# A change to a kernel

A Trainium2 kernel in Tile for eight cores. Each change is traced through the code before it is run; then its result is given, and at the end why.

## The reference

~~~python
import math
import jax, jax.numpy as jnp
from jax import lax
import numpy as np
D_MODEL = 1024
BATCH = 1
SEQ = 1024
DEPTH = 2
N_A = max(1, DEPTH // 2)
N_B = DEPTH - N_A
D_CONV = D_MODEL
CONV_K = 3
N_HEADS = 16
HEAD_DIM = D_MODEL // N_HEADS
D_ATTN = N_HEADS * HEAD_DIM
Q_BLOCK = 128
EPS = 1e-6
kernel_name = "yoco_shortconv_stickbreaking_adaln"
def rmsnorm(x, g):
    xf = x.astype(jnp.float32)
    y = xf * lax.rsqrt(jnp.mean(xf * xf, axis=-1, keepdims=True) + EPS)
    return (y * g.astype(jnp.float32)).astype(x.dtype)
def modulation(c, w, b, n):
    m = jax.nn.silu(c) @ w + b
    return jnp.split(m, n, axis=-1)
def modulated_norm(x, g, shift, scale):
    return rmsnorm(x, g) * (1.0 + scale[:, None, :]) + shift[:, None, :]
def causal_dwconv(u, w):
    return lax.conv_general_dilated(
        u, w[:, None, :].astype(u.dtype), window_strides=(1,),
        padding=[(CONV_K - 1, 0)], dimension_numbers=("NWC", "WIO", "NWC"),
        feature_group_count=u.shape[-1])
def short_conv_layer(x, c, mod_w, mod_b, norm_g, w_in, conv_w, w_out):
    shift, scale, gate = modulation(c, mod_w, mod_b, 3)
    h = modulated_norm(x, norm_g, shift, scale)
    proj = h @ w_in
    b_gate, c_gate, u, z = jnp.split(proj, 4, axis=-1)
    y = b_gate * causal_dwconv(c_gate * u, conv_w)
    y = y * jax.nn.silu(z)
    return x + gate[:, None, :] * (y @ w_out)
def stick_breaking_attention(q, k, v):
    seq = q.shape[2]
    inv_sqrt_d = 1.0 / math.sqrt(q.shape[-1])
    outs = []
    for i in range(seq // Q_BLOCK):
        q0 = i * Q_BLOCK
        kend = q0 + Q_BLOCK
        qb = q[:, :, q0:kend].astype(jnp.float32)
        kb = k[:, :, :kend].astype(jnp.float32)
        vb = v[:, :, :kend]
        z = jnp.einsum('bhqd,bhkd->bhqk', qb, kb) * inv_sqrt_d
        qpos = q0 + jnp.arange(Q_BLOCK)[:, None]
        kpos = jnp.arange(kend)[None, :]
        mask = kpos < qpos
        log_beta = jax.nn.log_sigmoid(z)
        log_1m_beta = jnp.where(mask, log_beta - z, 0.0)
        suffix = lax.cumsum(log_1m_beta, axis=3, reverse=True) - log_1m_beta
        a = jnp.where(mask, jnp.exp(log_beta + suffix), 0.0)
        outs.append(jnp.einsum('bhqk,bhkd->bhqd', a.astype(vb.dtype), vb))
    return jnp.concatenate(outs, axis=2)
def split_heads(t):
    b, s, _ = t.shape
    return t.reshape(b, s, N_HEADS, HEAD_DIM).transpose(0, 2, 1, 3)
def stick_breaking_layer(x, c, k, v, mod_w, mod_b, norm_g, w_qz, w_out):
    shift, scale, gate = modulation(c, mod_w, mod_b, 3)
    h = modulated_norm(x, norm_g, shift, scale)
    proj = h @ w_qz
    q, z = jnp.split(proj, 2, axis=-1)
    o = stick_breaking_attention(split_heads(q), k, v)
    b, _, s, _ = o.shape
    o = o.transpose(0, 2, 1, 3).reshape(b, s, D_ATTN)
    o = o * jax.nn.silu(z)
    return x + gate[:, None, :] * (o @ w_out)
def setup_float32(seed: int = 0) -> dict:
    key = jax.random.key(0)
    ks = jax.random.split(key, 20)
    D = D_MODEL
    nrm = lambda k, shape, s: jax.random.normal(k, shape, jnp.float32) * s
    return {
        "x": nrm(ks[0], (BATCH, SEQ, D), 1.0),
        "c": nrm(ks[1], (BATCH, D), 1.0),
        "a_mod_w": nrm(ks[2], (N_A, D, 3 * D), 0.02),
        "a_mod_b": nrm(ks[3], (N_A, 3 * D), 0.01),
        "a_norm_g": 1.0 + nrm(ks[4], (N_A, D), 0.02),
        "a_w_in": nrm(ks[5], (N_A, D, 4 * D_CONV), D ** -0.5),
        "a_conv_w": nrm(ks[6], (N_A, CONV_K, D_CONV), CONV_K ** -0.5),
        "a_w_out": nrm(ks[7], (N_A, D_CONV, D), D_CONV ** -0.5),
        "kv_mod_w": nrm(ks[8], (D, 2 * D), 0.02),
        "kv_mod_b": nrm(ks[9], (2 * D,), 0.01),
        "kv_norm_g": 1.0 + nrm(ks[10], (D,), 0.02),
        "w_kv": nrm(ks[11], (D, 2 * D_ATTN), D ** -0.5),
        "b_mod_w": nrm(ks[12], (N_B, D, 3 * D), 0.02),
        "b_mod_b": nrm(ks[13], (N_B, 3 * D), 0.01),
        "b_norm_g": 1.0 + nrm(ks[14], (N_B, D), 0.02),
        "b_w_qz": nrm(ks[15], (N_B, D, 2 * D_ATTN), D ** -0.5),
        "b_w_out": nrm(ks[16], (N_B, D_ATTN, D), D_ATTN ** -0.5),
        "final_norm_g": 1.0 + nrm(ks[17], (D,), 0.02),
    }
def reference_float32(x, c, a_mod_w, a_mod_b, a_norm_g, a_w_in, a_conv_w, a_w_out,
              kv_mod_w, kv_mod_b, kv_norm_g, w_kv,
              b_mod_w, b_mod_b, b_norm_g, b_w_qz, b_w_out, final_norm_g):
    k = v = None
    for layer in range(DEPTH):
        if layer < N_A:
            x = short_conv_layer(x, c, a_mod_w[layer], a_mod_b[layer], a_norm_g[layer],
                                 a_w_in[layer], a_conv_w[layer], a_w_out[layer])
        else:
            if layer == N_A:
                kv_shift, kv_scale = modulation(c, kv_mod_w, kv_mod_b, 2)
                hkv = modulated_norm(x, kv_norm_g, kv_shift, kv_scale)
                k_flat, v_flat = jnp.split(hkv @ w_kv, 2, axis=-1)
                k, v = split_heads(k_flat), split_heads(v_flat)
            j = layer - N_A
            x = stick_breaking_layer(x, c, k, v, b_mod_w[j], b_mod_b[j], b_norm_g[j],
                                     b_w_qz[j], b_w_out[j])
    return rmsnorm(x, final_norm_g)
_drawn_inputs = setup_float32
def setup_float32(seed=0):
    import zlib
    import numpy as np
    out = dict(_drawn_inputs(seed))
    spreads = {}
    factors = {'a_mod_b': 3.91,
     'a_norm_g': 3.72,
     'kv_mod_b': 8.0,
     'kv_norm_g': 8.0,
     'b_mod_b': 8.0,
     'b_norm_g': 8.0,
     'final_norm_g': 2.885}
    for name, (base, spread) in spreads.items():
        noise = np.random.default_rng([zlib.crc32(name.encode()), seed]).standard_normal(out[name].shape)
        drawn = base * np.exp(spread * noise) if base else spread * noise
        out[name] = __import__('jax').numpy.asarray(drawn.astype(out[name].dtype))
    for name, factor in factors.items():
        out[name] = (out[name] * factor).astype(out[name].dtype)
    return out
def setup_inputs():
    return {k: jnp.asarray(v).astype(jnp.bfloat16) for k, v in setup_float32(0).items()}
def reference(**inputs):
    out = reference_float32(**{k: v.astype(jnp.float32) for k, v in inputs.items()})
    return jax.tree.map(lambda v: v.astype(jnp.bfloat16), out)
~~~

## The kernel

This version passes the check below.

~~~python
from concourse import mybir, bass
AF = mybir.ActivationFunctionType
OP = mybir.AluOpType
AX = mybir.AxisListType
bf = mybir.dt.bfloat16
f16 = mybir.dt.float16
f32 = mybir.dt.float32
RG = [list(range(8))]
EPS = 1e-6
def input_shard_spec():
    ax = ("core_a", "core_b", "hbm")
    return {
        "a_mod_w": (None, None, ax),
        "a_mod_b": (None, ax),
        "kv_mod_w": (None, ax),
        "kv_mod_b": (ax,),
        "b_mod_w": (None, None, ax),
        "b_mod_b": (None, ax),
    }
def kernel(tc, ins, outs):
    nc = tc.nc
    ins = {k: t[tuple(slice(None) for _ in t.shape)] for k, t in ins.items()}
    PS = bass.MemoryType.PSUM
    with (
        tc.tile_pool(name="sb", bufs=1) as sb,
        tc.tile_pool(name="wk", bufs=2) as wk,
        tc.tile_pool(name="pbig", bufs=2, space=PS) as pbig,
        tc.tile_pool(name="pt", bufs=2, space=PS) as pt,
        tc.tile_pool(name="pm", bufs=1, space=PS) as pmm,
        tc.manual_schedule(),
    ):
        x = ins["x"][0]
        out = outs[0][0]
        queue = []
        def bulk(dst, src, depth=4):
            d = nc.sync.dma_start(out=dst, in_=src)
            if len(queue) >= depth:
                tc.add_manual_dep(
                    d.ins, queue[-depth].ins.name,
                    mybir.DependencyInfo(mybir.DependencyClass.Sync, mybir.DependencyReason.DATA),
                    reason="bounds the transfers in flight",
                )
            queue.append(d)
            return d
        def rows8(ap):
            return ap.rearrange("(a b) -> a b", b=128)
        def kxn(ap):
            return ap.rearrange("(a p) c -> p a c", p=128)
        warm0 = sb.tile([1, 1], f32, name="warm0")
        nc.vector.memset(warm0[:], 0.0)
        idle = sb.tile([128, 512], bf, name="idle")
        nc.vector.memset(idle[:], 0.0)
        vid = nc.vector.partition_id()
        nc.scalar.activation(warm0[:], warm0[:], AF.Silu)
        vecs = sb.tile([16, 128], bf, name="vecs")
        vecs2 = sb.tile([16, 128], bf, name="vecs2")
        nc.scalar.dma_start(out=vecs[0:8, :], in_=rows8(ins["c"][0]))
        bmoda = sb.tile([1, 384], bf, name="bmoda")
        nc.scalar.dma_start(out=bmoda[:], in_=ins["a_mod_b"])
        nc.scalar.dma_start(out=vecs[8:16, :], in_=rows8(ins["a_norm_g"][0]))
        wam = sb.tile([128, 8, 384], bf, name="wam", tag="s6")
        amw = kxn(ins["a_mod_w"][0])
        for k0, k1 in ((0, 3), (3, 6), (6, 8)):
            bulk(wam[:, k0:k1], amw[:, k0:k1])
        pid = nc.sync.partition_id()
        hh = (pid >> 2).with_bounds(min_val=0, max_val=1)
        g4 = (pid & 3).with_bounds(min_val=0, max_val=3)
        xtt = sb.tile([128, 4, 1024], bf, name="xtt", tag="s8x")
        xh = sb.tile([4, 1024], bf, name="xh")
        def load_x(s, j):
            bulk(xtt[:, 2 * s + j, :], x[bass.ds(hh * 256 + (512 * s + 128 * j), 128), :])
        wins = [sb.tile([128, 8, 2, 256], bf, name=f"win{i}", tag=("s8a", "s8b")[i]) for i in range(2)]
        winv = ins["a_w_in"][0].rearrange("(a p) (g c) -> p a g c", p=128, g=4)
        def load_win(i, j):
            src = (2, 1, 3, 0)[2 * i + j]
            for k0 in (0, 4):
                bulk(wins[i][:, k0:k0 + 4, j], winv[:, k0:k0 + 4, src, bass.ds(g4 * 256, 256)])
        load_x(0, 0)
        load_x(0, 1)
        load_win(0, 0)
        load_win(0, 1)
        load_x(1, 0)
        load_x(1, 1)
        nc.sync.dma_start(out=xh[0:2, :], in_=x[bass.ds(hh * 254, 2), :])
        nc.sync.dma_start(out=xh[2:4, :], in_=x[bass.ds(hh * 256 + 510, 2), :])
        cwr = sb.tile([3, 256], bf, name="cwr")
        nc.sync.dma_start(out=cwr[:], in_=ins["a_conv_w"][0][:, bass.ds(g4 * 256, 256)])
        load_win(1, 0)
        load_win(1, 1)
        wkm = sb.tile([128, 8, 640], bf, name="wkm")
        kmw = kxn(ins["kv_mod_w"])
        bmw = kxn(ins["b_mod_w"][0])
        xo = sb.tile([128, 1024], bf, name="xo")
        for s in range(4):
            nc.sync.dma_start(out=xo[32 * s:32 * s + 32, :], in_=x[bass.ds(pid * 32 + 256 * s, 32), :])
        nc.sync.dma_start(out=vecs2[0:8, :], in_=rows8(ins["kv_norm_g"]))
        nc.sync.dma_start(out=vecs2[8:16, :], in_=rows8(ins["b_norm_g"][0]))
        bmodb = sb.tile([1, 640], bf, name="bmodb")
        nc.sync.dma_start(out=bmodb[:, 0:256], in_=ins["kv_mod_b"].unsqueeze(0))
        nc.sync.dma_start(out=bmodb[:, 256:640], in_=ins["b_mod_b"])
        wao = sb.tile([128, 8, 1024], bf, name="wao", tag="s16")
        aow = kxn(ins["a_w_out"][0])
        def load_wao(o0, o1):
            for o in range(o0, o1):
                for k0 in (0, 4):
                    bulk(wao[:, k0:k0 + 4, o * 256:(o + 1) * 256], aow[:, k0:k0 + 4, o * 256:(o + 1) * 256], 3 if o > 1 else 4)
        load_wao(0, 2)
        for k0 in (0, 4):
            bulk(wkm[:, k0:k0 + 4, 0:256], kmw[:, k0:k0 + 4], 3)
        for k0, k1 in ((0, 3), (3, 6), (6, 8)):
            bulk(wkm[:, k0:k1, 256:640], bmw[:, k0:k1], 3)
        load_wao(2, 4)
        wp = sb.tile([128, 8, 4, 128], bf, name="wp")
        wqv = ins["b_w_qz"][0].rearrange("(a p) (g c) -> p a g c", p=128, g=2)
        wkv = ins["w_kv"].rearrange("(a p) (g c) -> p a g c", p=128, g=2)
        for g in (2, 0, 3, 1):
            v = wqv[:, :, g] if g < 2 else wkv[:, :, g - 2]
            for k0 in (0, 4):
                bulk(wp[:, k0:k0 + 4, g], v[:, k0:k0 + 4, bass.ds(pid * 128, 128)], 2)
        wbo = sb.tile([128, 8, 1024], bf, name="wbo")
        gfin = sb.tile([128, 256], bf, name="gfin")
        for c in range(4):
            nc.sync.dma_start(
                out=gfin[c * 32:(c + 1) * 32, :],
                in_=ins["final_norm_g"][c * 256:(c + 1) * 256].unsqueeze(0).broadcast_to([32, 256]),
            )
        ident = sb.tile([128, 128], bf, name="ident")
        nc.gpsimd.memset(ident[:], 0.0)
        nc.gpsimd.affine_select(
            out=ident[:], in_=ident[:], compare_op=OP.not_equal, fill=1.0, base=0,
            pattern=[[-1, 128]], channel_multiplier=1,
        )
        identh = sb.tile([128, 128], f16, name="identh")
        nc.gpsimd.tensor_copy(identh[:], ident[:])
        mneg = sb.tile([128, 128], bf, name="mneg")
        nc.gpsimd.memset(mneg[:], 0.0)
        nc.gpsimd.affine_select(
            out=mneg[:], in_=mneg[:], compare_op=OP.is_ge, fill=-1e30, base=-1,
            pattern=[[-1, 128]], channel_multiplier=1,
        )
        mhalf = sb.tile([128, 1], f32, name="mhalf")
        nc.gpsimd.memset(mhalf[:], -0.5)
        ones = sb.tile([128, 128], f32, name="ones")
        nc.gpsimd.memset(ones[:], 1.0)
        onesq = sb.tile([128, 128], bf, name="onesq")
        nc.gpsimd.memset(onesq[:], 1.0)
        onesb = sb.tile([128, 2], bf, name="onesb")
        nc.gpsimd.memset(onesb[:, 0:1], 1.0)
        nc.gpsimd.memset(onesb[:, 1:2], 0.0)
        zero1 = sb.tile([128, 1], f32, name="zero1")
        nc.gpsimd.memset(zero1[:], 0.0)
        quad = sb.tile([128, 4, 32], f32, name="quad")
        nc.gpsimd.tensor_tensor(quad[:, 0], ident[:, 0:32], ident[:, 32:64], OP.add)
        nc.gpsimd.tensor_tensor(quad[:, 1], ident[:, 64:96], ident[:, 96:128], OP.add)
        nc.gpsimd.tensor_tensor(quad[:, 0], quad[:, 0], quad[:, 1], OP.add)
        for c in range(1, 4):
            nc.gpsimd.tensor_copy(quad[:, c], quad[:, 0])
        def keep_warm(n):
            ps = pmm.tile([128, 512], f32, name="mm")
            for _ in range(n):
                nc.tensor.matmul(ps[:], ident[:], idle[:], start=True, stop=True)
        flags = sb.tile([128, 8], f32, name="flags")
        nc.gpsimd.memset(flags[:, 0:4], 0.0)
        nc.gpsimd.memset(flags[:, 4:8], 1.0)
        def rstd_of(ssq, n, name):
            ms = wk.tile([n, 1], f32, name=f"ms{name}")
            nc.vector.tensor_scalar(ms[:], ssq, 1.0 / 1024, EPS, op0=OP.mult, op1=OP.add)
            r = wk.tile([n, 1], f32, name=f"r{name}")
            nc.gpsimd.tensor_tensor(r[:], ms[:], mhalf[0:n, :], OP.pow)
            return r
        def hilo(src, shape, name):
            hl = sb.tile([*shape, 2], bf, name=name)
            nc.vector.tensor_copy(hl[..., 0], src)
            nc.vector.tensor_tensor(hl[..., 1], src, hl[..., 0], OP.subtract)
            return hl
        def interleave(*gens):
            gens = list(gens)
            while gens:
                gens = [g for g in gens if next(g, g) is not g]
        def opened(dsts):
            cm = tc.collective(replica_groups=RG, shared_outs=dsts, sems=len(dsts))
            cc = cm.__enter__()
            left = [len(dsts)]
            def sender(k):
                def send(src, **pattern):
                    inc = cc.remote_dma_broadcast_einops(dsts[k], src, remote_sem=cc.sems[k], **pattern)
                    cc.wait_inc(cc.sems[k], inc, acquire=[dsts[k]])
                    left[0] -= 1
                    if not left[0]:
                        cm.__exit__(None, None, None)
                return send
            return [sender(k) for k in range(len(dsts))]
        yrs = [sb.tile([128, 8, 2, 32], bf, name=f"yr{h}") for h in range(2)]
        xall = [sb.tile([128, 8, 8, 64], bf, name=f"xall{h}") for h in range(2)]
        modall = [sb.tile([128, 8, n], f32, name=f"modall{n}") for n in (3, 5)]
        send_mod1, send_mod2, send_y0, send_y1, send_x0, send_x1 = opened(
            [t[:] for t in modall] + [t[:].rearrange("p r c t -> p r (c t)") for t in yrs]
            + [t[:].rearrange("p r k t -> p r (k t)") for t in xall]
        )
        GATHER = dict(repeat="R p f -> S p R f")
        SCATTER = dict(rearrange="R p S f -> S p R f")
        vc = sb.tile([128, 38], f32, name="vc")
        fl = sb.tile([128, 1], f32, name="fl")
        nc.vector.tensor_copy(fl[:], flags[:, bass.ds(vid, 1)])
        keep_warm(5)
        pv = pt.tile([128, 64], bf, name="t")
        nc.tensor.transpose(pv[:, 0:8], vecs[0:8, :], ident[0:8, 0:8])
        sc = sb.tile([128, 8], f32, name="sc")
        nc.scalar.activation(sc[:], pv[:, 0:8], AF.Silu)
        sc2 = hilo(sc[:], [128, 8], "sc2")
        keep_warm(3)
        def modulate(w, nblk, bias, name, send, ps):
            for j in range(nblk):
                for k in range(8):
                    nc.tensor.matmul(ps[:, j, :], w[:, k, j * 128:(j + 1) * 128], sc2[:, k, :], start=(k == 0), stop=False)
                nc.tensor.matmul(
                    ps[:, j, :], bias[0:1, j * 128:(j + 1) * 128], onesb[0:1, :], start=False, stop=True
                )
                yield
            m = sb.tile([128, nblk], f32, name=name)
            nc.vector.tensor_reduce(m[:], ps[:], axis=AX.X, op=OP.add)
            send(m[:], **GATHER)
        for _ in modulate(wam, 3, bmoda, "moda", send_mod1, pt.tile([128, 3, 2], f32, name="t")):
            pass
        moda = modall[0][:].rearrange("p r j -> p (r j)")
        gsa = sb.tile([128, 8], f32, name="gsa")
        sha = moda[:, 0:8]
        gatea = moda[:, 16:24]
        hT = sb.tile([128, 8, 516], bf, name="hT", tag="s8h")
        def normed(rows, n):
            junk = wk.tile([n, 1024], bf, name="junk")
            ssq = wk.tile([n, 1], f32, name="ssqx")
            nc.scalar.activation(junk[:], rows, AF.Square, accum_out=ssq[:])
            r = wk.tile([n, 1], f32, name="rx")
            nc.gpsimd.tensor_scalar(r[:], ssq[:], 1024 * EPS, None, op0=OP.add)
            nc.gpsimd.tensor_tensor(r[:], r[:], mhalf[0:n, :], OP.pow)
            xn = wk.tile([n, 1024], bf, name="xn")
            nc.vector.tensor_scalar(xn[:], rows, r[:], 32.0, op0=OP.mult, op1=OP.mult)
            return xn
        def modulated(dst, src, k):
            if k < 4:
                nc.scalar.activation(dst, src, AF.Identity, scale=gsa[:, k:k + 1], bias=sha[:, k:k + 1])
            else:
                nc.vector.tensor_scalar(dst, src, gsa[:, k:k + 1], sha[:, k:k + 1], op0=OP.mult, op1=OP.add)
        def transposed_x(p, xn):
            for k in range(8):
                nc.tensor.transpose(p[:, k], xn[:, k * 128:(k + 1) * 128], ident[:])
        xoT = sb.tile([128, 8, 128], bf, name="xoT")
        cu = sb.tile([128, 2, 2, 258], bf, name="cu")
        x1T = [sb.tile([128, 8, 64], f32, name=f"x1T{h}") for h in range(2)]
        x1hl = []
        def proj_a(ps, i, js, s, cbs=(0, 1)):
            for cb in cbs:
                for n, k in enumerate((4, 0, 5, 1, 6, 2, 7, 3)):
                    for j in ((js,) if isinstance(js, int) else js):
                        nc.tensor.matmul(
                            ps[:, cb * 256:cb * 256 + 256] if isinstance(js, int) else ps[:, j, cb * 256:cb * 256 + 256], wins[i][:, k, j, cb * 128:cb * 128 + 128],
                            hT[:, k, 4 + s * 256:260 + s * 256], start=(n == 0), stop=(n == 7),
                        )
        def halo():
            ph = pmm.tile([128, 2, 2, 4], f32, name="po")
            for j in range(2):
                for cb in range(2):
                    for k in range(8):
                        nc.tensor.matmul(
                            ph[:, j, cb, :], wins[0][:, k, j, cb * 128:cb * 128 + 128], hT[:, k, 0:4],
                            start=(k == 0), stop=(k == 7),
                        )
            uh = sb.tile([128, 2, 4], f32, name="uh")
            nc.vector.tensor_copy(uh[:], ph[:, 0])
            ch = sb.tile([128, 2, 4], f32, name="ch")
            nc.vector.tensor_tensor(ch[:], ph[:, 1], uh[:], OP.mult)
            nc.vector.tensor_scalar(cu[:, 0, :, 0:2], ch[:, :, 0:2], fl[:], None, op0=OP.mult)
            nc.vector.tensor_copy(cu[:, 1, :, 0:2], ch[:, :, 2:4])
        cvs = [sb.tile([128, 2, 256], f32, name=f"cv{s}") for s in range(2)]
        def conv(s, j, cbs=(0, 1)):
            for cb in cbs:
                w, src, acc = vc[:, 32 + 2 * j + cb:33 + 2 * j + cb], cu[:, s, cb, j:j + 256], cvs[s][:, cb]
                if j == 2:
                    nc.vector.tensor_scalar(acc, src, w, None, op0=OP.mult)
                else:
                    nc.vector.scalar_tensor_tensor(acc, src, w, acc, OP.mult, OP.add)
        def gated_z(s, sz):
            csz = wk.tile([128, 512], f32, name="csz")
            nc.vector.tensor_tensor(csz[:], cvs[s][:].rearrange("p a b -> p (a b)"), sz[:], OP.mult)
            return csz
        def gated_c(s, p1):
            u = wk.tile([128, 512], f32, name="u")
            nc.scalar.copy(u[:], p1[:, 0])
            nc.vector.tensor_tensor(
                cu[:, s, :, 2:258], p1[:, 1].rearrange("p (a b) -> p a b", a=2), u[:].rearrange("p (a b) -> p a b", a=2), OP.mult
            )
        def gated_block(s, cb, p):
            u = wk.tile([128, 256], f32, name="ub", tag="u")
            nc.scalar.copy(u[:], p[:, 0])
            nc.vector.tensor_tensor(cu[:, s, cb, 2:258], p[:, 1], u[:], OP.mult)
        def proj_uc(p, s, cb, j):
            for n, k in enumerate((4, 0, 5, 1, 6, 2, 7, 3)):
                nc.tensor.matmul(
                    p[:, j], wins[0][:, k, j, cb * 128:cb * 128 + 128], hT[:, k, 4 + s * 256:260 + s * 256],
                    start=(n == 0), stop=(n == 7),
                )
        def silu_z(p2):
            sz = wk.tile([128, 512], f32, name="sz")
            nc.scalar.activation(sz[:], p2[:], AF.Silu)
            return sz
        last_y = [None]
        def send_y(s, p2, csz, send):
            y = wk.tile([128, 8, 2, 32], bf, name="y", tag="k1")
            last_y[0] = nc.vector.tensor_tensor(
                y[:], p2[:].rearrange("p (c S t) -> p S c t", c=2, S=8), csz[:].rearrange("p (c S t) -> p S c t", c=2, S=8), OP.mult
            )
            send(y[:].rearrange("p r c t -> p r (c t)"), **SCATTER)
        def out_a(px, s, half):
            yr = yrs[s]
            for o in range(4):
                for k in range(8):
                    nc.tensor.matmul(
                        px[:, o, :], wao[:, k, (half * 4 + o) * 128:(half * 4 + o + 1) * 128],
                        yr[:].rearrange("p (a g) c t -> p g c a t", a=2)[:, k // 2, k % 2], start=(k == 0), stop=(k == 7)
                    )
        sqs = [sb.tile([128, 8, 64], bf, name=f"sq{s}") for s in range(2)]
        def residual(px, s, half):
            o = slice(half * 4, half * 4 + 4)
            x1 = x1T[s]
            for j in range(4):
                k = half * 4 + j
                nc.vector.scalar_tensor_tensor(
                    x1[:, k], px[:, j], gatea[:, k:k + 1], xoT[:, k, s * 64:(s + 1) * 64], OP.mult, OP.add
                )
            nc.scalar.activation(sqs[s][:, o], x1[:, o], AF.Square)
        def rstd_1(s):
            pss = pt.tile([64, 1], f32, name="t")
            for k in range(8):
                nc.tensor.matmul(pss[:], sqs[s][:, k, :], onesb[:, 0:1], start=(k == 0), stop=(k == 7))
            return rstd_of(pss[:], 64, "1")
        def spread(r):
            dg = wk.tile([64, 64], f32, name="dg")
            nc.vector.tensor_scalar(dg[:], ident[0:64, 0:64], r[:], None, op0=OP.mult)
            prb = pt.tile([128, 64], f32, name="t")
            nc.tensor.matmul(prb[:], ones[0:64, :], dg[:], start=True, stop=True)
            return prb
        last_xn1 = [None]
        def send_x(s, prb, send):
            xn1 = wk.tile([128, 8, 64], bf, name="xn1", tag="k1")
            last_xn1[0] = nc.vector.tensor_tensor(xn1[:], x1T[s][:], prb[:].unsqueeze(1).broadcast_to([128, 8, 64]), OP.mult)
            send(xn1[:].rearrange("p k t -> p (k t)"), **GATHER)
        keep_warm(5)
        p0a = pt.tile([128, 4, 256], bf, name="t")
        p0b = pt.tile([128, 4, 256], bf, name="t")
        xn0 = normed(xtt[:, 0, :], 128)
        xn1 = normed(xtt[:, 1, :], 128)
        pv2 = pmm.tile([128, 64], bf, name="po")
        nc.tensor.transpose(pv2[:, 0:16], vecs[0:16, :], ident[0:16, 0:16])
        nc.vector.tensor_copy(vc[:, 8:16], pv2[:, 8:16])
        for j, xn in ((0, xn0), (1, xn1)):
            for k in (4, 0, 5, 1, 6, 2, 7, 3):
                p = p0a if k < 4 else p0b
                nc.tensor.transpose(p[:, k % 4, j * 128:j * 128 + 128], xn[:, k * 128:(k + 1) * 128], ident[:])
        keep_warm(3)
        nc.vector.scalar_tensor_tensor(gsa[:], moda[:, 8:16], 1.0, vc[:, 8:16], OP.add, OP.mult)
        for k in range(8):
            modulated(hT[:, k, 4:260], (p0a if k < 4 else p0b)[:, k % 4, :], k)
        xn2 = normed(xtt[:, 2, :], 128)
        xn3 = normed(xtt[:, 3, :], 128)
        xnh = normed(xh[:], 4)
        p1 = pbig.tile([128, 2, 512], f32, name="big")
        proj_a(p1, 0, (0, 1), 0)
        gated_c(0, p1)
        p2 = pt.tile([128, 8, 128], bf, name="t")
        transposed_x(p2, xn2)
        p3 = pt.tile([128, 8, 128], bf, name="t")
        transposed_x(p3, xn3)
        ph = pmm.tile([128, 8, 4], bf, name="po")
        for k in range(8):
            nc.tensor.transpose(ph[:, k, :], xnh[:, k * 128:(k + 1) * 128], ident[0:4, 0:4])
        hh1 = sb.tile([128, 8, 4], f32, name="hh1")
        nc.vector.tensor_tensor(hh1[:], ph[:], gsa[:].unsqueeze(2).broadcast_to([128, 8, 4]), OP.mult)
        nc.vector.tensor_tensor(hT[:, :, 0:4], hh1[:], sha.unsqueeze(2).broadcast_to([128, 8, 4]), OP.add)
        pv3 = pmm.tile([128, 64], bf, name="mm")
        for cb in range(2):
            nc.tensor.transpose(pv3[:, cb * 4:cb * 4 + 3], cwr[:, cb * 128:(cb + 1) * 128], ident[0:3, 0:3])
        nc.vector.tensor_copy(vc[:, 32:38].rearrange("p (j c) -> p c j", c=2), pv3[:, 0:8].rearrange("p (c j) -> p c j", c=2)[:, :, 0:3])
        pz = pbig.tile([128, 512], f32, name="big")
        proj_a(pz, 1, 0, 0)
        for j, p in ((0, p2), (1, p3)):
            for k in range(8):
                dst, src = hT[:, k, 260 + 128 * j:388 + 128 * j], p[:, k, :]
                if j == 0:
                    nc.scalar.activation(dst, src, AF.Identity, scale=gsa[:, k:k + 1], bias=sha[:, k:k + 1])
                else:
                    nc.vector.tensor_scalar(dst, src, gsa[:, k:k + 1], sha[:, k:k + 1], op0=OP.mult, op1=OP.add)
        sz0 = silu_z(pz)
        conv(0, 2)
        halo()
        conv(0, 1)
        conv(0, 0)
        pb = pmm.tile([128, 512], f32, name="mm")
        proj_a(pb, 1, 1, 0)
        csz = gated_z(0, sz0)
        send_y(0, pb, csz, send_y0)
        p1 = [pbig.tile([128, 2, 256], f32, name="big") for _ in range(2)]
        for j in range(2):
            proj_uc(p1[0], 1, 0, j)
        gated_block(1, 0, p1[0])
        po = pt.tile([128, 8, 128], bf, name="t")
        for k in range(8):
            nc.tensor.transpose(po[:, k, :], xo[:, k * 128:(k + 1) * 128], ident[:])
        nc.scalar.copy(xoT[:], po[:])
        pv4 = pt.tile([128, 64], bf, name="t")
        nc.tensor.transpose(pv4[:, 0:16], vecs2[:], ident[0:16, 0:16])
        nc.vector.tensor_copy(vc[:, 16:32], pv4[:, 0:16])
        px0 = [pmm.tile([128, 4, 64], f32, name="mm")]
        mods = modulate(wkm, 5, bmodb, "mod2", send_mod2, pmm.tile([128, 5, 2], f32, name="po"))
        next(mods)
        next(mods)
        out_a(px0[0], 0, 0)
        conv(1, 2, (0,))
        conv(1, 1, (0,))
        conv(1, 0, (0,))
        residual(px0[0], 0, 0)
        proj_uc(p1[1], 1, 1, 0)
        px0.append(pt.tile([128, 4, 64], f32, name="t"))
        out_a(px0[1], 0, 1)
        residual(px0[1], 0, 1)
        mod2 = modall[1]
        mkv = sb.tile([128, 16], f32, name="mkv")
        mb = sb.tile([128, 24], f32, name="mb")
        gsk = sb.tile([128, 8], f32, name="gsk")
        gsb = sb.tile([128, 8], f32, name="gsb")
        for _ in mods:
            pass
        r0 = rstd_1(0)
        nc.vector.tensor_copy(mkv[:].rearrange("p (r j) -> p r j", j=2), mod2[:, :, 0:2])
        nc.vector.tensor_copy(mb[:].rearrange("p (r j) -> p r j", j=3), mod2[:, :, 2:5])
        nc.vector.scalar_tensor_tensor(gsk[:], mkv[:, 8:16], 1.0, vc[:, 16:24], OP.add, OP.mult)
        nc.vector.scalar_tensor_tensor(gsb[:], mb[:, 8:16], 1.0, vc[:, 24:32], OP.add, OP.mult)
        proj_uc(p1[1], 1, 1, 1)
        wpf = sb.tile([128, 4, 8, 128], bf, name="wpf")
        def fold_p(eng, g, k0, k1):
            for k in range(k0, k1):
                scale = (gsb if g < 2 else gsk)[:, k:k + 1]
                if eng is nc.scalar:
                    eng.mul(wpf[:, g, k], wp[:, k, g], scale)
                else:
                    eng.tensor_scalar(wpf[:, g, k], wp[:, k, g], scale, None, op0=OP.mult)
        fold_p(nc.scalar, 2, 0, 4)
        prb0 = spread(r0)
        send_x(0, prb0, send_x0)
        fold_p(nc.gpsimd, 2, 4, 8)
        gated_block(1, 1, p1[1])
        conv(1, 2, (1,))
        conv(1, 1, (1,))
        conv(1, 0, (1,))
        pz = pbig.tile([128, 512], f32, name="big")
        proj_a(pz, 1, 0, 1)
        sz1 = silu_z(pz)
        nc.scalar.activation(warm0[:], warm0[:], AF.Sigmoid)
        shk = hilo(mkv[:, 0:8], [128, 8], "shk")
        shb = hilo(mb[:, 0:8], [128, 8], "shb")
        csz = gated_z(1, sz1)
        pb = pmm.tile([128, 512], f32, name="mm")
        proj_a(pb, 1, 1, 1)
        send_y(1, pb, csz, send_y1)
        fold_p(nc.scalar, 0, 0, 4)
        fold_p(nc.vector, 0, 4, 8)
        dgk = sb.tile([128, 8, 128], bf, name="dgk")
        def gate_diagonals(k0, k1):
            for k in range(k0, k1):
                nc.vector.tensor_scalar(dgk[:, k], ident[:], mb[:, 16 + k:17 + k], None, op0=OP.mult)
        grow = sb.tile([128, 1024], bf, name="grow")
        b2 = sb.tile([128, 4], f32, name="b2")
        def load_wbo(k0, k1, after):
            for k in range(k0, k1):
                d = nc.sync.dma_start(out=wbo[:, k], in_=ins["b_w_out"][0][k * 128:(k + 1) * 128, :])
                tc.add_manual_dep(
                    d.ins, after.ins.name,
                    mybir.DependencyInfo(mybir.DependencyClass.Sync, mybir.DependencyReason.DATA),
                    reason="keeps the exchange first",
                )
        load_wbo(0, 4, last_y[0])
        def shifted(gs):
            pb2 = pbig.tile([128, 4, 2], f32, name="big")
            for g in gs:
                for k in range(8):
                    nc.tensor.matmul(pb2[:, g, :], wp[:, k, g, :], (shb if g < 2 else shk)[:, k, :], start=(k == 0), stop=(k == 7))
            for g in gs:
                nc.vector.tensor_reduce(b2[:, g:g + 1], pb2[:, g:g + 1, :], axis=AX.X, op=OP.add)
        def gate_rows():
            pg = pbig.tile([128, 8, 128], f32, name="big")
            for k in range(8):
                nc.tensor.matmul(pg[:, k, :], onesq[:], dgk[:, k], start=True, stop=True)
            nc.scalar.copy(grow[:, 0:512], pg[:, 0:4].rearrange("p a b -> p (a b)"))
            nc.scalar.copy(grow[:, 512:1024], pg[:, 4:8].rearrange("p a b -> p (a b)"))
        nfold = [0]
        def fold(eng, n):
            for _ in range(n):
                if nfold[0] < 16:
                    k, c = nfold[0] // 2, nfold[0] % 2
                    nfold[0] += 1
                    w = wbo[:, k, c * 512:(c + 1) * 512]
                    eng.tensor_tensor(w, w, grow[:, c * 512:(c + 1) * 512], OP.mult)
        qkv = sb.tile([128, 2, 1024], bf, name="qkv")
        qT, kT = qkv[:, 0, :], qkv[:, 1, :]
        vT = sb.tile([128, 1025], f16, name="vT")
        nc.gpsimd.memset(vT[:, 0:1], 0.0)
        dvT = sb.tile([128, 1024], f16, name="dvT")
        dv = sb.tile([128, 8, 128], f16, name="dv")
        zs = sb.tile([128, 1024], f32, name="zs")
        ps_z, sgz = {}, {}
        def project(ps, h, g):
            cols = slice(h * 512, h * 512 + 512)
            for k in range(8):
                if k == 4:
                    yield
                rhs = xall[h][:, :, k, :].rearrange("p r (a t) -> p a r t", a=2)
                nc.tensor.matmul(ps[:], wpf[:, g, k, :], rhs, start=(k == 0), stop=(k == 7))
            bias = b2[:, g:g + 1]
            if g == 0:
                nc.scalar.activation(qT[:, cols], ps[:], AF.Identity, bias=bias)
            elif g == 2:
                nc.scalar.activation(kT[:, cols], ps[:], AF.Identity, bias=bias)
            elif g == 3:
                c0 = h * 512
                nc.scalar.activation(vT[:, c0 + 1:c0 + 513], ps[:], AF.Identity, bias=bias)
            else:
                ps_z[h], sgz[h] = ps, wk.tile([128, 512], f32, name="sgz", tag="u")
                nc.scalar.activation(sgz[h][:], ps[:], AF.Sigmoid, bias=bias)
        def turn_v(h):
            c0 = h * 512
            p = pt.tile([128, 4, 128], f16, name="t")
            for j in range(4):
                nc.tensor.transpose(p[:, j, :], dvT[:, c0 + j * 128:c0 + (j + 1) * 128], identh[:])
            nc.scalar.copy(dv[:, h * 4:h * 4 + 4, :], p[:])
        sbuf = [sb.tile([128, 2, 1024], f32, name=f"sbuf{i}", tag=("s8a", "s8b")[i]) for i in range(2)]
        Pt = sb.tile([128, 3, 2, 1024], f16, name="Pt", tag="s8x")
        aTb = sb.tile([128, 2, 2, 8, 128], f16, name="aTb", tag="s8h")
        falls = sb.tile([128, 4, 8, 256], bf, name="falls", tag="s16")
        gTs = [sb.tile([128, 8, 32], bf, name=f"gT{h}") for h in range(4)]
        grs = [sb.tile([128, 8, 32], bf, name=f"gr{h}") for h in range(4)]
        ORDER = (3, 2, 5, 4, 7, 6, 1, 0)
        def weigh(i):
            u = ORDER.index(i)
            n = 128 * (i + 1)
            zt = [pbig.tile([128, 1024], f32, name="big") for _ in range(2)]
            for c0 in range(0, n, 512):
                c1 = min(n, c0 + 512)
                last = c1 == n
                for e in range(2):
                    rows = slice(e * 64, e * 64 + 64)
                    nc.tensor.matmul(zt[e][:, c0:c1], qT[rows, i * 128:(i + 1) * 128], kT[rows, c0:c1], start=True, stop=not last)
                if last:
                    for e in range(2):
                        nc.tensor.matmul(zt[e][:, n - 128:n], ident[:], mneg[:], start=False, stop=True)
            for e in range(2):
                nc.scalar.activation(sbuf[u % 2][:, e, 0:n], zt[e][:, 0:n], AF.Sigmoid, scale=-0.125)
        def stick(i, e):
            u = ORDER.index(i)
            n = 128 * (i + 1)
            P, s = Pt[:, u % 3, e, 0:n], sbuf[u % 2][:, e, 0:n]
            nc.vector.tensor_tensor_scan(P[:, ::-1], s[:, ::-1], zero1[:].broadcast_to([128, n]), 1.0, OP.mult, OP.add)
            nc.gpsimd.affine_select(
                out=P[:, n - 128:n], in_=P[:, n - 128:n], compare_op=OP.is_ge, fill=0.0, base=-1,
                pattern=[[-1, 128]], channel_multiplier=1,
            )
        def turn(i):
            u = ORDER.index(i)
            for e in range(2):
                P = Pt[:, u % 3, e, :]
                p = pt.tile([128, 8, 128], f16, name="t")
                for j in range(i + 1):
                    nc.tensor.transpose(p[:, j, :], P[:, j * 128:(j + 1) * 128], identh[:])
                nc.scalar.copy(aTb[:, u % 2, e, 0:i + 1, :], p[:, 0:i + 1, :])
        def apply(i):
            u = ORDER.index(i)
            po = pmm.tile([128, 128], f32, name="po")
            nc.tensor.matmul(po[:], identh[:], vT[:, i * 128:(i + 1) * 128], start=True, stop=False)
            for j in range(i + 1):
                for e in range(2):
                    rows = slice(e * 64, e * 64 + 64)
                    nc.tensor.matmul(po[rows, :], dv[:, j, rows], aTb[:, u % 2, e, j, :], start=False, stop=(j == i))
            pos[i] = po
        pos = {}
        def gate(i):
            po = pos.pop(i)
            S0 = (i % 2) * 4
            nc.vector.tensor_tensor(
                gTs[i // 2][:, S0:S0 + 4, :], po[:].rearrange("p (S t) -> p S t", t=32),
                zs[:, i * 128:(i + 1) * 128].rearrange("p (S t) -> p S t", t=32), OP.mult,
            )
        senders = []
        def finish(n, slot):
            s, a = n // 2, n % 2
            gr = grs[n]
            fall = falls[:, n]
            ps = (pbig if slot == "big" else pmm).tile([128, 256], f32, name=slot)
            for k in range(8):
                for c in range(4):
                    nc.tensor.matmul(
                        ps[c * 32:c * 32 + 32, :], gr[:, k, :], wbo[:, k, c * 256:c * 256 + 256], start=(k == 0), stop=False,
                        tile_position=(0, c * 32),
                    )
            for j in range(2):
                for q in range(2):
                    for c in range(4):
                        nc.tensor.matmul(
                            ps[c * 32:c * 32 + 32, j * 128:(j + 1) * 128], x1hl[s][:, c * 2 + j, a * 32:a * 32 + 32, q], ident[:],
                            start=False, stop=(j == 1 and q == 1), tile_position=(0, c * 32),
                        )
            junk = wk.tile([128, 256], bf, name="junk2", tag="junk")
            ssq = wk.tile([128, 1], f32, name="ssqf")
            nc.scalar.activation(junk[:], ps[:], AF.Square, accum_out=ssq[:])
            yield
            pss = pt.tile([128, 1], f32, name="t")
            nc.tensor.matmul(pss[:], quad[:].rearrange("p a b -> p (a b)"), ssq[:], start=True, stop=True)
            r = rstd_of(pss[:], 128, "f")
            yield
            fin = wk.tile([128, 256], bf, name="fin")
            nc.vector.scalar_tensor_tensor(fin[:], ps[:], r[:], gfin[:], OP.mult, OP.mult)
            senders[4 + n](fin[:], **GATHER)
            ov = out.rearrange("(n r t) f -> n t r f", n=4, r=8)
            for c in range(4):
                (nc.scalar if n == 0 and c % 2 else nc.sync).dma_start(
                    out=ov[n, :, :, c * 256:(c + 1) * 256], in_=fall[c * 32:c * 32 + 32],
                )
        parts = {}
        px1 = []
        def step(op, arg):
            i = int(arg[0]) if arg else 0
            if op == "P":
                key = arg[0:2]
                if key not in parts:
                    parts[key] = project(pmm.tile([128, 512], f32, name=arg[3:]), i, int(arg[1]))
                next(parts[key], None)
            elif op == "B":
                shifted([int(c) for c in arg])
            elif op == "w":
                fold_p(nc.scalar if arg[3] == "a" else nc.vector, i, int(arg[1]), int(arg[2]))
            elif op == "O":
                if i == 0:
                    px1[:] = [pt.tile([128, 4, 64], f32, name="t") for _ in range(2)]
                out_a(px1[i], 1, i)
                residual(px1[i], 1, i)
            elif op == "R":
                px1.append(rstd_1(1))
            elif op == "Q":
                send_x(1, spread(px1.pop()), send_x1)
                load_wbo(4, 8, last_xn1[0])
                senders.extend(opened([g[:] for g in grs] + [falls[:, n] for n in range(4)]))
            elif op == "h":
                x1hl.append(hilo(x1T[i][:], [128, 8, 64], f"x1hl{i}"))
            elif op == "d":
                gate_diagonals(i * 4, i * 4 + 4)
            elif op == "E":
                gate_rows()
            elif op == "D":
                c0 = i * 512
                nc.vector.tensor_tensor(dvT[:, c0:c0 + 512], vT[:, c0:c0 + 512], vT[:, c0 + 1:c0 + 513], OP.subtract)
            elif op == "S":
                nc.vector.scalar_tensor_tensor(zs[:, i * 512:i * 512 + 512], ps_z[i][:], b2[:, 1:2], sgz[i][:], OP.add, OP.mult)
            elif op == "V":
                turn_v(i)
            elif op == "Z":
                weigh(i)
            elif op == "C":
                stick(i, int(arg[1]))
            elif op == "T":
                turn(i)
            elif op == "A":
                apply(i)
            elif op == "g":
                gate(i)
            elif op == "X":
                senders[i](gTs[i][:], **SCATTER)
            elif op == "F":
                if i not in parts:
                    parts[i] = finish(i, arg[2:])
                next(parts[i], None)
            elif op == "K":
                keep_warm(i)
            elif op == "G":
                fold(nc.gpsimd, 1)
        plan = """B20 P02apo P02bpo O0 P00amm O1 P00bmm R h0 w304d w348a d0 d1 Q P03apo E B31 P03bpo w108d P01amm
            P01bmm Z3 C31 C30 Z2 D0 S0 G G C20 C21 V0 T3 h1 P12amm P12bmm A3 P10amm T2 g3 P10bmm Z5 A2 C50 g2
            C51 P13amm P13bmm  X1 Z4 D1 V1 P11amm P11bmm C41 T5 C40 S1 Z7 A5 C70 g5 G G G Z6 C71 T4 A4 G G Z1 g4
            T7 C60 C61 A7 G G G G G G G G G X2 F10mm T6 C11 C10 F11mm g7 F12mm Z0 C00 T1 A6 g6 F20big C01 A1 T0
            X3 g1 A0 g0 X0 F21big F30mm F00big F22big F31mm F01big F32mm F02big"""
        for st in plan.split():
            step(st[0], st[1:])
~~~

## The check

Each version is built for the chip and then run in the instruction-level simulator with its race detector on. The run must end, and the outputs must be finite and agree with the reference within bounds. A version can fail by a data race, a semaphore race, a deadlock, NaN or inf, wrong values, a read of memory that it has not written, or a refusal by the build. The simulator fills memory that was never written with NaN and refuses most reads of bytes that still belong to an earlier tile. Tile gives a tile its slot at its first write; tiles of one tag take their slots in the order in which the code first writes them, while other ready work may be reordered; a deadlock over slots is found when the kernel is built.

## Change 1, to the kernel above

~~~diff
--- before.py
+++ after.py
@@ -42,6 +42,13 @@
                 )
             queue.append(d)
             return d
+        def load_after(dst, src, after):
+            d = nc.sync.dma_start(out=dst, in_=src)
+            tc.add_manual_dep(
+                d.ins, after.ins.name,
+                mybir.DependencyInfo(mybir.DependencyClass.Sync, mybir.DependencyReason.DATA),
+                reason="keeps the exchange first",
+            )
         def rows8(ap):
             return ap.rearrange("(a b) -> a b", b=128)
         def kxn(ap):
@@ -113,10 +120,12 @@
         wp = sb.tile([128, 8, 4, 128], bf, name="wp")
         wqv = ins["b_w_qz"][0].rearrange("(a p) (g c) -> p a g c", p=128, g=2)
         wkv = ins["w_kv"].rearrange("(a p) (g c) -> p a g c", p=128, g=2)
-        for g in (2, 0, 3, 1):
+        def wp_source(g, k0):
             v = wqv[:, :, g] if g < 2 else wkv[:, :, g - 2]
+            return v[:, k0:k0 + 4, bass.ds(pid * 128, 128)]
+        for g in (2, 0):
             for k0 in (0, 4):
-                bulk(wp[:, k0:k0 + 4, g], v[:, k0:k0 + 4, bass.ds(pid * 128, 128)], 2)
+                bulk(wp[:, k0:k0 + 4, g], wp_source(g, k0), 2)
         wbo = sb.tile([128, 8, 1024], bf, name="wbo")
         gfin = sb.tile([128, 256], bf, name="gfin")
         for c in range(4):
@@ -430,12 +439,14 @@
         gsb = sb.tile([128, 8], f32, name="gsb")
         for _ in mods:
             pass
+        keep_warm(1)
         r0 = rstd_1(0)
         nc.vector.tensor_copy(mkv[:].rearrange("p (r j) -> p r j", j=2), mod2[:, :, 0:2])
         nc.vector.tensor_copy(mb[:].rearrange("p (r j) -> p r j", j=3), mod2[:, :, 2:5])
         nc.vector.scalar_tensor_tensor(gsk[:], mkv[:, 8:16], 1.0, vc[:, 16:24], OP.add, OP.mult)
         nc.vector.scalar_tensor_tensor(gsb[:], mb[:, 8:16], 1.0, vc[:, 24:32], OP.add, OP.mult)
         proj_uc(p1[1], 1, 1, 1)
+        keep_warm(1)
         wpf = sb.tile([128, 4, 8, 128], bf, name="wpf")
         def fold_p(eng, g, k0, k1):
             for k in range(k0, k1):
@@ -447,6 +458,9 @@
         fold_p(nc.scalar, 2, 0, 4)
         prb0 = spread(r0)
         send_x(0, prb0, send_x0)
+        for g in (3, 1):
+            for k0 in (0, 4):
+                load_after(wp[:, k0:k0 + 4, g], wp_source(g, k0), last_xn1[0])
         fold_p(nc.gpsimd, 2, 4, 8)
         gated_block(1, 1, p1[1])
         conv(1, 2, (1,))
@@ -472,12 +486,7 @@
         b2 = sb.tile([128, 4], f32, name="b2")
         def load_wbo(k0, k1, after):
             for k in range(k0, k1):
-                d = nc.sync.dma_start(out=wbo[:, k], in_=ins["b_w_out"][0][k * 128:(k + 1) * 128, :])
-                tc.add_manual_dep(
-                    d.ins, after.ins.name,
-                    mybir.DependencyInfo(mybir.DependencyClass.Sync, mybir.DependencyReason.DATA),
-                    reason="keeps the exchange first",
-                )
+                load_after(wbo[:, k], ins["b_w_out"][0][k * 128:(k + 1) * 128, :], after)
         load_wbo(0, 4, last_y[0])
         def shifted(gs):
             pb2 = pbig.tile([128, 4, 2], f32, name="big")
@@ -538,7 +547,7 @@
         falls = sb.tile([128, 4, 8, 256], bf, name="falls", tag="s16")
         gTs = [sb.tile([128, 8, 32], bf, name=f"gT{h}") for h in range(4)]
         grs = [sb.tile([128, 8, 32], bf, name=f"gr{h}") for h in range(4)]
-        ORDER = (3, 2, 5, 4, 7, 6, 1, 0)
+        ORDER = (3, 2, 1, 0, 7, 6, 5, 4)
         def weigh(i):
             u = ORDER.index(i)
             n = 128 * (i + 1)
@@ -680,10 +689,10 @@
                 keep_warm(i)
             elif op == "G":
                 fold(nc.gpsimd, 1)
-        plan = """B20 P02apo P02bpo O0 P00amm O1 P00bmm R h0 w304d w348a d0 d1 Q P03apo E B31 P03bpo w108d P01amm
-            P01bmm Z3 C31 C30 Z2 D0 S0 G G C20 C21 V0 T3 h1 P12amm P12bmm A3 P10amm T2 g3 P10bmm Z5 A2 C50 g2
-            C51 P13amm P13bmm  X1 Z4 D1 V1 P11amm P11bmm C41 T5 C40 S1 Z7 A5 C70 g5 G G G Z6 C71 T4 A4 G G Z1 g4
-            T7 C60 C61 A7 G G G G G G G G G X2 F10mm T6 C11 C10 F11mm g7 F12mm Z0 C00 T1 A6 g6 F20big C01 A1 T0
-            X3 g1 A0 g0 X0 F21big F30mm F00big F22big F31mm F01big F32mm F02big"""
+        plan = """w304a B20 P02apo w048a w348d P02bpo d1 O0 d0 O1 w104d P00amm P00bmm B31 R P03apo E Q P03bpo G Z3
+            P01amm h1 D0 G G V0 Z2 w148d C31 G C30 C21 G P01bmm S0 Z1 P10apo P10bpo C10 C20 G T3 h0 Z0 C11 G
+            P12amm P12bmm G A3 C00 T2 G g3 Z7 C01 T1 A2 g2 G P13amm C70 P13bmm G Z6 C71 T0 G P11amm X1 D1 G A1 G
+            g1 P11bmm T7 C60 A0 V1 S1 g0 G X0 C61 G Z5 F10mm Z4 C50 F11mm A7 C51 g7 F12mm T6 C40 T5 F00mm A6 C41
+            g6 X3 F01mm T4 F02mm A5 g5 A4 g4 X2 F30mm F31mm F20big F32mm F21big F22big"""
         for st in plan.split():
             step(st[0], st[1:])
~~~

### Trace

1. The hunks, in order.
 - `load_after(dst, src, after)` is new: an SP DMA plus a manual Sync edge to `after`.
 - The `wp` load loop now covers g in (2, 0) only, through `wp_source`.
 - Two `keep_warm(1)` calls are added around `rstd_1(0)` and `proj_uc(p1[1], 1, 1, 1)`; PSUM tag "mm" in `pmm`, one slot.
 - After `send_x(0, ...)`, the loads of `wp` g = 3, 1 are issued, tied to `last_xn1[0]`.
 - `load_wbo` now calls `load_after`.
 - `ORDER` becomes (3, 2, 1, 0, 7, 6, 5, 4); it sets the slots of `sbuf`, `Pt` and `aTb`.
 - `plan` is rewritten: the order of every late step, and the arguments of `w`, `P` and `F`.

2. Moved `wp` loads. Are g = 3 and g = 1 written before their first read? `load_after(wp[:, k0:k0 + 4, g], ...)` for k0 = 0 and 4 stands before the plan. The first readers are `w304a` (g 3, k 0..3) and `B31`, both later in code, so Tile records the read after write. `fold_p(nc.scalar, 2, 0, 4)` and the fold of g 0 read groups loaded earlier. `last_xn1[0]` is set inside `send_x` just before the loop, so `.ins` exists. Could the SP queue block itself? Its waits are on the vector product for half 0, then on `last_y[0]`, which was set by `send_y(1, ...)`. Neither needs a later SP transfer, since `wins` and `wao` were issued earlier. No cycle.

3. Added `keep_warm(1)`. Tag "mm" has one slot. The earlier holder `px0[0]` was last read by `residual(px0[0], 0, 0)`, before `for _ in mods`. The other open tile is `p1[1]` in "big". The next "mm" user is `pb` for `proj_a(pb, 1, 1, 1)`. `ident` and `idle` are written. Each matmul is 512 fp32 columns, one bank. It closes.

4. `w` steps. `w048a` folds g 0, k 4..7 again, though `fold_p(nc.vector, 0, 4, 8)` already did. It reads `wp` and `gsb`, both unchanged, so it rewrites the same product, and it stands before `P00amm`. Group 3 is folded by `w304a` and `w348d` before `P03apo`. Group 1: `w104d` precedes `P01amm`, which runs k 0..3 before its yield at k == 4, and `w148d` precedes `P01bmm`. `B20` and `B31` fill `b2` before the activations that use it.

5. Slots under the new `ORDER`, where u(3, 2, 1, 0, 7, 6, 5, 4) = 0..7.
 - `sbuf[u % 2]`: Z1 (slot 0) follows C31, C30; Z0 (slot 1) follows C21, C20; Z7 follows C10, C11; Z6 follows C00, C01; Z5 follows C70, C71; Z4 follows C60, C61.
 - `Pt[u % 3]`: C00 (slot 0) follows T3; C70 (slot 1) follows T2; C60 (slot 2) follows T1; C50 (slot 0) follows T0; C40 (slot 1) follows T7.
 - `aTb[u % 2]`: T1 follows A3, T0 follows A2, T7 follows A1, T6 follows A0, T5 follows A7, T4 follows A6.
 Every T has both of its C steps before it. Tile orders the reuse, and no live data is overwritten in program order.

6. Operands of the attention. Z3..Z0 need half 0 of qT and kT, from P00b and P02b. Z7..Z4 need half 1: P10b and P12b stand before Z7. D0 and V0 precede A3. P13b precedes D1, V1 and A7. S0 precedes g3; S1 precedes g7. X1 follows g3 and g2, X0 follows g1 and g0, X3 follows g7 and g6, X2 follows g5 and g4.

7. PSUM slots in the plan. Does an open generator hold "mm" or "po" while another step needs it? P03 holds "po" across E ("big") and Q ("t"). P01 holds "mm" until S0, with no other "mm" user between. P10 uses "po" back to back, before A3. P11 holds "mm" through A1 and A0, which use "po", until S1; F10 comes afterwards. Each A is followed by its own g before the next A. F10..F12, F00..F02 and F30..F32 take "mm" in sequence, while F20 uses "big". In "t", O0 and O1 each finish with a `residual` before R. No slot cycle appears.

8. `G` count. Before F10: one in plan line 1, six in line 2, five in line 3, two around A1, one after g0 and one after C61. That is 1 + 6 + 5 + 4 = 16, matching the 16 blocks of `nfold`. E filled `grow` and Q issued `load_wbo(4, 8, ...)` before the first G.

9. The `h` steps. The handler is `x1hl.append(hilo(x1T[i][:], [128, 8, 64], f"x1hl{i}"))`. The list position comes from call order, not from i. The old plan ran h0, then h1, giving x1hl = [half 0, half 1]. The new plan reads `P01amm h1 D0 ... T3 h0 Z0`. Is the list then reversed? After h1 it holds [hilo of x1T[1]]; after h0 it holds [hilo of x1T[1], hilo of x1T[0]]. The diff does not touch the handler, and no other line reorders the list.

10. The readers. `finish` sets `s, a = n // 2, n % 2` and multiplies `x1hl[s][:, c * 2 + j, a * 32:a * 32 + 32, q]` into `ps`. First trip F10: n = 1, s = 0, a = 1, so entry 0 is read, which is half 1's residual, columns 32..63. F00 reads half 1's columns 0..31. F30 has s = 1 and reads half 0. F20 is the last and also reads half 0. The attention part is indexed by `grs[n]` and belongs to the right rows. So all four row blocks get the residual x1 of rows 512 away. Shapes match, both tiles are written, and names differ, so neither the build nor the read checks object.

11. Size. `ps` is the sum of the attention output and x1, then normalised by its own ssq. x1 carries x with unit spread, so a swap of independent rows changes outputs by the order of their own value. Everything stays finite.

12. Forecast. The moved loads, slot orders, fold count and PSUM tags close. The reversed `x1hl` list is certain on every schedule, and it is met as finite outputs with the wrong residual in every block.

Verdict before the run: it gives wrong values (chance of passing: 3 in 100).

### Result

The version gave wrong values.

~~~text
AssertionError: relative error 1.363996e+00 > 2e-2
assert 1.3639958355092061 < 0.02
~~~

## Trying a fix

Step 9 found this fault: `h1` before `h0` reverses `x1hl`, so `finish` adds the other half's residual, giving relative error 1.363996e+00 against the bound 2e-2 (0.02). A repair must bind each entry to its half; keying by `i` does so and keeps the new `plan`.

~~~diff
--- before.py
+++ after.py
@@ -258,5 +258,5 @@
         cu = sb.tile([128, 2, 2, 258], bf, name="cu")
         x1T = [sb.tile([128, 8, 64], f32, name=f"x1T{h}") for h in range(2)]
-        x1hl = []
+        x1hl = {}
         def proj_a(ps, i, js, s, cbs=(0, 1)):
             for cb in cbs:
@@ -658,5 +658,5 @@
                 senders.extend(opened([g[:] for g in grs] + [falls[:, n] for n in range(4)]))
             elif op == "h":
-                x1hl.append(hilo(x1T[i][:], [128, 8, 64], f"x1hl{i}"))
+                x1hl[i] = hilo(x1T[i][:], [128, 8, 64], f"x1hl{i}")
             elif op == "d":
                 gate_diagonals(i * 4, i * 4 + 4)
~~~

`x1hl[s]` in `finish` now names the half that `s` names, whatever the order of the `h` steps, and both entries exist before F10. The two tiles keep their shapes, names and place of first write, so space and instruction order do not change. The failing run already reached the comparison, so a deadlock or refusal is unlikely; the remaining risk is a smaller value error, perhaps in the reordered slots, hidden behind the swap. Chance of passing: 95 in 100.

The patched version passed the check.

The run confirms that keying `x1hl` by `i` closes the fault: the outputs agree within the bound, and no second fault shows under the new `plan`; the patched version was not run on a chip. The patch cures the fault and gives up no overlap and no part of the change. Running `h0` before `h1` in `plan` would be another place to mend, but it would leave the handler dependent on call order. The extra `keep_warm(1)` calls and the moved `wp` loads were not tested alone.

## Why change 1 failed

The deciding rule comes from the code and is that of a Python list: `append` gives an entry the position of its call, whatever its argument says. The kernel before the change had the same handler, and the order of its plan, `h0` before `h1`, protected it. A chip would run the same wrong operands, so it would be harmed too; not run.

The trace in hindsight. The forecast before the first run was right. Step 9 decided it, by asking whether the list is reversed, and step 10 followed the swap to all four row blocks; both hold. The slot sequences of step 5, the tag order of step 7 and the 16 folds of step 8 (1 + 6 + 7 + 2 by plan line) recount correctly. One detail of step 2 is false: `B31` is not the first reader of the rest of the moved groups, since `w348d` (g 3, k 4..7) and `w104d` (g 1, k 0..3) stand before it in the plan. All of them come after the loads in code, so the step's conclusion holds. The first result fits step 11's estimate of an error as large as the values themselves, and the pass of the patched version agrees with the view that the loads, slots, folds and tags close.

To carry over. When a plan of steps is reordered, check each handler that appends to a list which is later read by position: the old call order may have been what gave each entry its meaning.
